# A change to a kernel

A Trainium2 kernel in raw Bass for eight cores. Each change is traced through the code before it is run; then its result is given, and at the end why.

## The inputs

From the reference program:

~~~python
D_MODEL = 1024
BATCH = 1
SEQ = 512
DEPTH = 1
HEAD_DIM = 64
SC_WIDTH = D_MODEL
SC_HEADS = SC_WIDTH // HEAD_DIM
SC_WIN = 3
SSM_WIDTH = D_MODEL
SSM_HEADS = SSM_WIDTH // HEAD_DIM
SSM_GROUPS = 2
SSM_STATE = 128
SSM_CONV = 4
SSM_CHUNK = 128
SSM_GN = SSM_GROUPS * SSM_STATE
SSM_CONV_DIM = SSM_WIDTH + 2 * SSM_GN
MIX_WIDTH = SC_WIDTH + SSM_WIDTH
IN_WIDTH = 3 * SC_WIDTH + SSM_WIDTH + SSM_CONV_DIM + SSM_HEADS
IN_SPLITS = [SC_WIDTH, 2 * SC_WIDTH, 3 * SC_WIDTH, 3 * SC_WIDTH + SSM_WIDTH,
             3 * SC_WIDTH + SSM_WIDTH + SSM_CONV_DIM]
PEER_HEADS = 8
PEER_NKEYS = 128
PEER_EXPERTS = PEER_NKEYS * PEER_NKEYS
PEER_TOPK = 16
PEER_DKEY = 256
PEER_HALF = PEER_DKEY // 2
PEER_BLOCK = 128
DEEPNORM_ALPHA = (2.0 * DEPTH) ** 0.25
DEEPNORM_BETA = (8.0 * DEPTH) ** -0.25
LN_EPS = 1e-5
RMS_EPS = 1e-6
kernel_name = "hymba_conv_ssd_peer_deepnorm_adaln"
_drawn_inputs = setup_inputs
def setup_inputs(seed: int = 0) -> dict:
    key = jax.random.key(seed)
    ks = jax.random.split(key, 24)
    f32 = jnp.float32
    nrm = lambda k, shp, s: jax.random.normal(k, shp, f32) * s
    dt0 = jnp.exp(jax.random.uniform(ks[9], (DEPTH, SSM_HEADS), f32, math.log(1e-3), math.log(1e-1)))
    return {
        "x": nrm(ks[0], (BATCH, SEQ, D_MODEL), 1.0),
        "c": nrm(ks[1], (BATCH, D_MODEL), 1.0),
        "w_cond": nrm(ks[2], (DEPTH, D_MODEL, 6 * D_MODEL), 0.2 * D_MODEL ** -0.5),
        "b_cond": nrm(ks[3], (DEPTH, 6 * D_MODEL), 0.02),
        "w_in": nrm(ks[4], (DEPTH, D_MODEL, IN_WIDTH), D_MODEL ** -0.5),
        "sc_conv_w": nrm(ks[5], (DEPTH, SC_WIN, SC_WIDTH), SC_WIN ** -0.5),
        "ssm_conv_w": nrm(ks[6], (DEPTH, SSM_CONV, SSM_CONV_DIM), SSM_CONV ** -0.5),
        "ssm_conv_b": nrm(ks[7], (DEPTH, SSM_CONV_DIM), 0.02),
        "dt_bias": dt0 + jnp.log(-jnp.expm1(-dt0)),
        "a_log": jnp.log(jax.random.uniform(ks[10], (DEPTH, SSM_HEADS), f32, 1.0, 16.0)),
        "d_skip": 1.0 + nrm(ks[11], (DEPTH, SSM_HEADS), 0.02),
        "sc_norm_w": 1.0 + nrm(ks[12], (DEPTH, SC_WIDTH), 0.02),
        "ssm_norm_w": 1.0 + nrm(ks[13], (DEPTH, SSM_WIDTH), 0.02),
        "w_out": nrm(ks[14], (DEPTH, MIX_WIDTH, D_MODEL), DEEPNORM_BETA * MIX_WIDTH ** -0.5),
        "ln1_g": 1.0 + nrm(ks[15], (DEPTH, D_MODEL), 0.02),
        "ln1_b": nrm(ks[16], (DEPTH, D_MODEL), 0.02),
        "w_query": nrm(ks[17], (DEPTH, D_MODEL, PEER_HEADS * PEER_DKEY), D_MODEL ** -0.5),
        "sub_keys1": nrm(ks[18], (DEPTH, PEER_HEADS, PEER_NKEYS, PEER_HALF), PEER_HALF ** -0.5),
        "sub_keys2": nrm(ks[19], (DEPTH, PEER_HEADS, PEER_NKEYS, PEER_HALF), PEER_HALF ** -0.5),
        "expert_u": nrm(ks[20], (DEPTH, PEER_EXPERTS, D_MODEL), D_MODEL ** -0.5),
        "expert_v": nrm(ks[21], (DEPTH, PEER_EXPERTS, D_MODEL), DEEPNORM_BETA),
        "ln2_g": 1.0 + nrm(ks[22], (DEPTH, D_MODEL), 0.02),
        "ln2_b": nrm(ks[23], (DEPTH, D_MODEL), 0.02),
    }
def setup_inputs(seed=0):
    import zlib
    import numpy as np
    out = dict(_drawn_inputs(seed))
    spreads = {}
    factors = {'d_skip': 2.868, 'ln2_g': 2.82, 'ln2_b': 2.909}
    for name, (base, spread) in spreads.items():
        noise = np.random.default_rng([zlib.crc32(name.encode()), seed]).standard_normal(out[name].shape)
        drawn = base * np.exp(spread * noise) if base else spread * noise
        out[name] = __import__('jax').numpy.asarray(drawn.astype(out[name].dtype))
    for name, factor in factors.items():
        out[name] = (out[name] * factor).astype(out[name].dtype)
    return out
~~~

## The kernel

This version passes the check below. Parts that the changes do not touch are left out, as marked.

~~~python
import math
from contextlib import ExitStack
import concourse.bass as bass
from concourse import mybir
F32 = mybir.dt.float32
F32R = mybir.dt.float32r
U32 = mybir.dt.uint32
ALU = mybir.AluOpType
ACT = mybir.ActivationFunctionType
AX_X = mybir.AxisListType.X
P = 128
CORES = 8
T, D = 512, 1024
TOK = T // CORES
WIN = T
OWN0 = WIN - TOK
KD = D // P
HD, SH, NG = 64, 16, 2
HPG = SH // NG
GW = HPG * HD
K_SC, K_SSM = 3, 4
SCR = TOK + K_SC - 1
KB = D // P
NXB = KB + NG
NXC = NXB + NG
C_COLS = TOK + K_SSM
PRIOR = 4
TT = PRIOR + 1
HEADS, TOPK, NKEYS = 8, 16, 128
HH = HEADS // 2
EXPERTS = NKEYS * NKEYS
LN_EPS, RMS_EPS = 1e-5, 1e-6
ALPHA = 2.0 ** 0.25
FLOOR = -3.0e38
RING = 10
EARLY = 4
C_RING = 4
CONSTS = 24
FIRST_PARAMS = 2
PARAMS = 9
SLOTS = 6
TILES = HH * TOPK
HALVED = 6
SC0 = NXC
Z0 = SC0 + 24
OUT0 = Z0 + 8
Q0 = OUT0 + 16
PIECES = Q0 + 4
UNITS = PIECES // 2 + 6
FIRST, SECOND, GATE1, SHIFT2, SCALE2, GATE2 = range(6)
AHEAD = 2 * KD
HELD_FROM = RING - AHEAD // 2
ORDER = (0, 1, 2, 3, 4, 5, 6, 10, 7, 11, 8, 9)
ROW_TILES = (2, 4, 34, 36)
XA_AFTER, KEYS_AFTER = 16, 29
def slot_of(n):
    return (n - EARLY) % RING
def use_of(n):
    return (n - EARLY) // RING + 1
def layer(nc, a, out):
    with ExitStack() as ctx:
        def sb(name, shape, dt=F32):
            return ctx.enter_context(nc.sbuf_tensor(name, shape, dt))
        def sem(name):
            return ctx.enter_context(nc.semaphore(name))
        banks = ctx.enter_context(nc.psum_tensor("banks", [P, 8, 512], F32))
        bank = [banks[:, i, :] for i in range(8)]
        raw = sb("weights", [P, RING, 2 * D])
        csum = sb("cond_sums", [P, 3, D])
        g1, g2 = sb("gate1_rows", [P, GW]), sb("gate2_rows", [P, GW])
        ident, ones, grp = sb("identity", [P, P]), sb("ones", [P, P]), sb("head_mean", [P, P])
        after, upto = sb("later_tokens", [P, P]), sb("tokens_up_to", [P, TOK])
        both, apart = sb("mean_of_halves", [P, P]), sb("half_difference", [P, P])
# ... lines 74 to 88 left out
        cum, ecum = sb("cums", [P, HPG]), sb("exp_cums", [P, HPG])
# ... lines 90 to 99 left out
        def region(*turns):
            def size(turn):
                return sum(4 * math.prod(shape[1:]) for _, shape, _ in turn)
            longest = max(range(len(turns)), key=lambda i: size(turns[i]))
            held = {}
            for i, turn in enumerate(turns):
                if i != longest:
                    with ExitStack() as passing:
                        held[i] = [passing.enter_context(nc.sbuf_tensor(*t)) for t in turn]
            held[longest] = [sb(*t) for t in turns[longest]]
            return [held[i] for i in range(len(turns))]
        (xT, early), \
            (xde, y, xtok, xdt, state, csb, prod, bsb, conv, ysq, ysc, rs, ymix, btm, cbm), \
            (uv,) = region(
                [("xT", [P, KD, WIN], F32), ("early_weights", [P, EARLY, 2 * D], F32)],
                [("x_weighted", [P, 2, D], F32), ("y", [P, GW], F32), ("x_tokens", [P, GW], F32),
                 ("x_dt", [P, GW], F32), ("state", [P, D], F32),
# ... lines 117 to 121 left out
        (xbT, cT), (keys, u2T, scores, qsb, qT, st, rest, val, idx, idf, tv, pos, pof, picks, gsum) = region(
            [("xb_channels", [P, NXB, WIN], F32), ("c_channels", [P, NG, TOK], F32)],
            [("keys", [P, 2 * HEADS, NKEYS], F32), ("u2_T", [P, KD, TOK], F32),
# ... lines 125 to 128 left out
             ("pair_index_f", [P, 2, TOPK], F32), ("picks", [P, 2, TOPK], F32), ("gate_sum", [P, 2], F32)])
        (craw,), (lnr, lnsrc) = region([("cond_raw", [P, C_RING, D], F32)],
                                       [("ln_rows", [P, 4, GW], F32), ("ln_row_halves", [NG, 4, GW], F32)])
        xd = sb("u2_twice", [P, D])
        (acc,), (xa,) = region([("conv_sums", [P, 2, WIN], F32)], [("residual", [P, GW], F32)])
        uo = sb("u1_own", [P, KD, SCR])
        (decay,), (dtr_rows,) = region([("decay", [P, HPG, TOK], F32)], [("dt_rows", [P, WIN], F32)])
        zs = xde[:, 0, 0:GW]
        dtr = dtr_rows[:, :]
        w_loaded = [sem(f"w_loaded{i}") for i in range(RING)]
        e_loaded = [sem(f"early_loaded{i}") for i in range(EARLY)]
        h_loaded = [sem(f"held_cond_loaded{i}") for i in range(AHEAD)]
        c_loaded = [sem(f"cond_loaded{i}") for i in range(C_RING)]
        x_loaded = [sem(f"xT_loaded{i}") for i in range(2)]
        gathered = [sem(f"gathered{i}") for i in range(SLOTS)]
        s = {n: sem(n) for n in (
            "c_in", "first_in", "par_in", "hrows_in", "b_gates_in", "row_mm", "row_out", "xa_in", "keys_in", "rows_in",
            "stored", "consts", "cact", "cond_used", "cond_mm", "cond_out", "tap", "gate_mm", "gate_out",
            "u1", "own", "piece", "queries",
            "conv", "xbc", "dtr_mm", "dtr_out", "dt_mm", "dt_x", "dt_exp", "dt_w", "dt_ln", "adt", "E_mm", "E_exp",
            "wgt", "cumrow_mm", "seg", "decay", "cum", "ecum", "z_out", "xt_mm", "xde", "bt_out", "st_mm", "state",
            "xo_mm", "xo_out", "xdt", "cb_mm", "cbm", "weights", "yoff_mm", "ydiag_mm", "yoff_out", "gated", "ysum",
            "yln", "yrstd", "ynorm", "yT_mm", "yT", "c_out", "prod", "b_out", "pT_mm", "bT_mm", "pT_out", "ysc",
            "ysq", "mean_mm", "mean_ln", "rstd", "sc_done", "xa_scaled",
            "stats", "var", "ln_ln", "ln_rstd", "shift", "normed", "zT_mm", "u2T", "dup_mm", "xd",
            "q_out", "qT_mm", "qT", "sc_mm", "scores", "shifted", "gexp", "eidx", "dot", "gelu", "diag", "tile_mm",
            "sum_mm", "pair_mm", "scaled", "chain")}
        def summed_at(p):
            return HALVED // 2 + p // 2 + 1 if p < HALVED else p + 1
        def cols(c):
            return slice(c * P, min((c + 1) * P, OWN0)) if c < PRIOR else slice(OWN0, WIN)
        def width(c):
            return cols(c).stop - cols(c).start
        def heads(ap):
            return ap.rearrange("p (h d) -> p h d", d=HD)
        def half(h):
            return slice(h * TOK, (h + 1) * TOK)
        def per_head(ap, n):
            return ap.unsqueeze(2).to_broadcast([n, ap.shape[1], HD])
        def unit(n):
            return early[:, n, :] if n < EARLY else raw[:, slot_of(n), :]
        def piece(q):
            return unit(q // 2)[:, (q % 2) * D:(q % 2 + 1) * D]
        def load_unit(eng, n):
            done = e_loaded[n] if n < EARLY else w_loaded[slot_of(n)]
            eng.dma_start(unit(n), a["w_all"][n]).then_inc(done, 16)
        def cond_unit(i):
            if i < AHEAD:
                return raw[:, HELD_FROM + i // 2, (i % 2) * D:(i % 2 + 1) * D]
            return craw[:, (i - AHEAD) % C_RING, :]
        def cond_signal(i):
            if i < AHEAD:
                return h_loaded[i], 16
            return c_loaded[(i - AHEAD) % C_RING], 16 * ((i - AHEAD) // C_RING + 1)
        def load_cond(eng, first, n):
            for i in range(first, first + n):
                if i >= AHEAD + C_RING:
                    eng.wait_ge(s["cond_used"], i - C_RING + 1)
                eng.dma_start(cond_unit(i), a["w_cond"][i]).then_inc(cond_signal(i)[0], 16)
        def unit_wait(eng, n):
            if n < EARLY:
                eng.wait_ge(e_loaded[n], 16)
            else:
                eng.wait_ge(w_loaded[slot_of(n)], 16 * use_of(n))
        with nc.Block() as block:
            @block.sync
            def _(sp):
                sp.dma_start(cact[:, 0, :], a["cT"]).then_inc(s["c_in"], 16)
                def load_x(h):
                    ks = slice(4 * h, 4 * h + 4)
                    sp.dma_start(xT[:, ks, :], a["xT"][:, ks, :]).then_inc(x_loaded[h], 16)
                load_cond(sp, 0, KD)
                load_x(0)
                load_unit(sp, 0)
                load_unit(sp, 1)
                load_cond(sp, KD, KD)
                load_x(1)
                for n in range(2, UNITS):
                    if n >= EARLY + RING:
                        sp.wait_ge(s["piece"], NXC if n - RING in (4, 5) else 2 * (n - RING) + 2)
                    elif n >= EARLY:
                        sp.wait_ge(s["cond_used"], AHEAD + 1 + 3 * (n - EARLY) // 2)
                    load_unit(sp, n)
                    if n == EARLY:
                        for g, which in ((g1, GATE1), (g2, GATE2)):
                            for h in range(2):
                                first = which * D + h * GW
                                sp.dma_start(g[half(h), :], a["b_cond"][0, first:first + GW].partition_broadcast(TOK))\
                                    .then_inc(s["b_gates_in"], 16)
                    if n == XA_AFTER:
                        sp.wait_ge(s["xbc"], NXC)
                        for h in range(2):
                            sp.dma_start(xa[half(h), :], a["x_own"][:, h * GW:(h + 1) * GW]).then_inc(s["xa_in"], 16)
                    if n == KEYS_AFTER:
                        sp.wait_ge(s["yoff_mm"], 1)
                        sp.dma_start(keys[:, :, :], a["keysT"]).then_inc(s["keys_in"], 16)
                sp.wait_ge(s["cond_used"], 6 * KD)
                for r, name in enumerate(("ln1_g", "ln1_b", "ln2_g", "ln2_b")):
                    for h in range(2):
                        sp.dma_start(lnsrc[h:h + 1, r, :], a[name][:, h * GW:(h + 1) * GW]).then_inc(s["rows_in"], 16)
                sp.wait_ge(s["scaled"], 1)
                sp.dma_start(out[:, 0:GW], xa[half(0), :]).then_inc(s["stored"], 16)
                sp.wait_ge(s["stored"], 32)
            @block.gpsimd
            def _(pool):
                links = [0]
                def const(ins):
                    links[0] += 1
                    ins.then_inc(s["consts"], 1)
                    pool.wait_ge(s["consts"], links[0])
                for t, v in ((ident, 0.0), (ones, 1.0), (after, 1.0), (grp, 0.0)):
                    const(pool.memset(t[:, :], v))
                const(pool.memset(upto[:, :], 1.0))
                const(pool.memset(dtb[:, :, :, :], 0.0))
                const(pool.memset(dtr_rows[:, :], 0.0))
                for h in range(2):
                    const(pool.memset(grp[h * HD:(h + 1) * HD, h * HD:(h + 1) * HD], 1.0 / HD))
                const(pool.affine_select(out=ident[:, :], in_=ident[:, :], compare_op=ALU.not_equal, fill=1.0, base=0,
                                         pattern=[[-1, P]], channel_multiplier=1))
                const(pool.affine_select(out=after[:, :], in_=after[:, :], compare_op=ALU.is_gt, fill=0.0, base=0,
                                         pattern=[[-1, P]], channel_multiplier=1))
                for h in range(2):
                    const(pool.affine_select(out=upto[half(h), :], in_=upto[half(h), :], compare_op=ALU.is_ge, fill=0.0,
                                             base=0, pattern=[[1, TOK]], channel_multiplier=-1))
                const(pool.memset(half_of[:, :], 1.0))
                const(pool.affine_select(out=half_of[:, :], in_=half_of[:, :], compare_op=ALU.is_ge, fill=0.0, base=0,
                                         pattern=[[1, P]], channel_multiplier=-TOK))
                const(pool.affine_select(out=half_of[:, :], in_=half_of[:, :], compare_op=ALU.is_ge, fill=0.0,
                                         base=TOK - 1, pattern=[[-1, P]], channel_multiplier=TOK))
                const(pool.tensor_tensor(sel[:, :], ident[:, 0:TOK], ident[:, TOK:P], ALU.add))
                twice = sel[:, :].unsqueeze(1).to_broadcast([P, 2, TOK])
                const(pool.tensor_scalar(both[:, :].rearrange("p (h t) -> p h t", h=2), twice, 0.5, None, ALU.mult))
                for h, sign in enumerate((1.0, -1.0)):
                    const(pool.tensor_scalar(apart[half(h), :], both[half(h), :], sign, None, ALU.mult))
                const(pool.tensor_tensor(sel_dt[:, :], ident[:, 0:SH], ident[:, 32:32 + SH], ALU.add))
                const(pool.tensor_tensor(sel_dt[:, :], sel_dt[:, :], ident[:, 64:64 + SH], ALU.add))
                const(pool.tensor_tensor(sel_dt[:, :], sel_dt[:, :], ident[:, 96:96 + SH], ALU.add))
                const(pool.iota(iota[:, :], [[1, TOPK]], base=0, channel_multiplier=0,
                                allow_small_or_imprecise_dtypes=True))
                assert links[0] == CONSTS
                pool.wait_ge(s["cond_used"], AHEAD)
                load_cond(pool, AHEAD, 6 * KD - AHEAD)
                for i in range(TILES):
                    j, k = i // TOPK, i % TOPK
                    if k % 8 == 0:
                        pool.wait_ge(s["eidx"], 2 * j + k // 8 + 1)
                    if i >= SLOTS:
                        pool.wait_ge(s["tile_mm"], i - SLOTS + 1)
                    pool.indirect_dma_start(uv[:, i % SLOTS, :], None, a["uv"],
                                            bass.IndirectOffsetOnAxis(ap=eidx[:, j, k:k + 1], axis=0))\
                        .then_inc(gathered[i % SLOTS], 16)
            @block.scalar
            def _(act):
                for tile, name in ((bcond[:, :], "b_condT"), (halo[:, :, :], "halo")):
                    act.dma_start(tile, a[name]).then_inc(s["first_in"], 16)
                act.wait_ge(s["c_in"], 16)
                act.activation(cact[:, 1, :], cact[:, 0, :], ACT.Silu).then_inc(s["cact"], 1)
                act.wait_ge(s["cond_used"], KD)
                for tile, name in ((wdt[:, :, :], "w_dt"), (ssw[:, :, :], "ssm_conv_wT"), (ssb[:, :], "ssm_conv_bT"),
                                   (valid[:, :], "valid"), (scw[:, :, :], "sc_conv_wT"), (scn[:, :], "sc_norm_wT"),
# ... lines 289 to 295 left out
                def pieces_done(n):
                    act.wait_ge(s["piece"], n)
                def last_tap(p, m):
                    n = WIN if m < NXB else TOK
                    first = 0 if m < NXB else C_COLS - TOK
                    act.activation(acc[:, p % 2, 0:n], bank[m % HALVED][:, first:first + n], ACT.Copy,
                                   scale=ssw[:, m, K_SSM - 1:K_SSM]).then_inc(s["tap"], 1)
                def silu(p, m):
                    act.wait_ge(s["conv"], p + 1)
                    o = xbT[:, m, :] if m < NXB else cT[:, m - NXB, :]
                    act.activation(o, acc[:, p % 2, 0:WIN if m < NXB else TOK], ACT.Silu, bias=ssb[:, m:m + 1])\
                        .then_inc(s["xbc"], 1)
# ... lines 308 to 327 left out
                def bt_copy(c):
                    act.wait_ge(s["xt_mm"], c + 1)
                    if c:
                        act.wait_ge(s["st_mm"], c)
                    act.activation(btm[0:width(c), :], bank[7][0:width(c), 256:512], ACT.Copy).then_inc(s["bt_out"], 1)
                act.preload_act_table_set("natural_log_exp_and_others")
                act.wait_ge(s["E_mm"], 1)
                act.wait_ge(s["cum"], 1)
                act.activation(expE[:, :, :], bank[7][:, 128:128 + PRIOR * SH]
                               .rearrange("p (c h) -> p c h", h=SH), ACT.Exp).then_inc(s["E_exp"], 1)
                act.activation(ecum[:, :], bank[7][:, 192:192 + HPG], ACT.Exp).then_inc(s["ecum"], 1)
                act.wait_ge(s["seg"], 1)
                act.activation(decay[:, :, :], decay[:, :, :], ACT.Exp).then_inc(s["decay"], 1)
                def sc_rstd(h):
                    act.wait_ge(s["mean_mm"], h + 1)
                    if h:
                        act.wait_ge(s["sc_done"], h)
                    r2 = rs[:, :, :].rearrange("p j t -> p (j t)")
                    act.activation(r2, bank[(6, 2)[h]][:, 0:4 * TOK], ACT.Ln, bias=eps[:, 0:1]).then_inc(s["mean_ln"], 1)
                    act.wait_ge(s["mean_ln"], h + 1)
                    act.activation(r2, r2, ACT.Exp, scale=-0.5).then_inc(s["rstd"], 1)
                def sc_square(h):
                    act.wait_ge(s["ysc"], h + 1)
                    act.activation(ysq[:, :, :], ysc[:, :, :], ACT.Square).then_inc(s["ysq"], 1)
                def c_copy(h):
                    if h:
                        act.wait_ge(s["prod"], h)
                    act.activation(csb[:, :], bank[(2, 6)[h]][0:SCR, :], ACT.Copy).then_inc(s["c_out"], 1)
                def b_copy(h):
                    if h:
                        act.wait_ge(s["bT_mm"], h)
                    act.activation(bsb[:, :], bank[6][:, :], ACT.Copy).then_inc(s["b_out"], 1)
# ... lines 360 to 391 left out
                def ln_rstd(i):
                    act.wait_ge(s["var"], i + 1)
                    act.activation(rstd[:, i:i + 1], var[:, i:i + 1], ACT.Ln, bias=eps[:, 1:2]).then_inc(s["ln_ln"], 1)
                    act.wait_ge(s["ln_ln"], i + 1)
                    act.activation(rstd[:, i:i + 1], rstd[:, i:i + 1], ACT.Exp, scale=-0.5).then_inc(s["ln_rstd"], 1)
# ... lines 397 to 400 left out
                def queries_out(j):
                    if j == 0:
                        act.wait_ge(s["piece"], PIECES)
                    else:
                        act.wait_ge(s["queries"], j)
                        act.wait_ge(s["qT_mm"], j)
                    act.activation(qsb[:, :], bank[1][:, :], ACT.Copy).then_inc(s["q_out"], 1)
                def queries_T_out(j):
                    act.wait_ge(s["qT_mm"], j + 1)
                    if j:
                        act.wait_ge(s["sc_mm"], j)
                    act.activation(qT[:, :, :], bank[7][:, 256:512].rearrange("p (m t) -> p m t", t=TOK), ACT.Copy)\
                        .then_inc(s["qT"], 1)
                def scores_out(j):
                    act.wait_ge(s["sc_mm"], j + 1)
                    act.activation(scores[:, j, :], bank[0][:, 0:2 * NKEYS], ACT.Copy).then_inc(s["scores"], 1)
                def gate_exp(j):
                    act.wait_ge(s["shifted"], j + 1)
                    act.activation(gates[:, j, :], gates[:, j, :], ACT.Exp, accum_out=gsum[:, 0:1]).then_inc(s["gexp"], 1)
# ... lines 420 to 450 left out
            def _(dve):
                links = [0]
                def link(ins):
                    links[0] += 1
                    ins.then_inc(s["chain"], 1)
                    dve.wait_ge(s["chain"], links[0])
                link(dve.memset(eps[:, 0:1], RMS_EPS))
                link(dve.memset(eps[:, 1:2], LN_EPS))
                def cond_units(first, n):
                    for i in range(first, first + n):
# ... lines 461 to 463 left out
                        if k == 0 and g >= 3:
                            dve.wait_ge(*((s["cond_mm"], 1), (s["cond_mm"], 2), (s["gate_mm"], 2))[g - 3])
                        if k == 0:
                            ins = dve.tensor_scalar(o, w, cact[:, 1, 0:1], None, ALU.mult)
                        else:
                            ins = dve.scalar_tensor_tensor(out=o, in0=w, scalar=cact[:, 1, k:k + 1], in1=o,
                                                           op0=ALU.mult, op1=ALU.add)
                        ins.then_inc(s["cond_used"], 1)
                        dve.wait_ge(s["cond_used"], i + 1)
                def half_columns(h):
                    dve.wait_ge(s["cond_mm"], h + 1)
                    dve.wait_ge(s["first_in"], 16 * FIRST_PARAMS)
                    o, summed, b = (t[:, 0:2 * KD].rearrange("p (a k) -> p a k", a=2)[:, :, 4 * h:4 * h + 4]
                                    for t in (cond, bank[7], bcond))
                    dve.tensor_tensor(o, summed, b, ALU.add).then_inc(s["cond_out"], 1)
                    dve.wait_ge(s["cond_out"], h + 1)
                    link(dve.tensor_scalar(o[:, 1, :], o[:, 1, :], 1.0, None, ALU.add))
                def gate_rows(g, n, o):
                    dve.wait_ge(s["b_gates_in"], 64)
                    dve.wait_ge(s["gate_mm"], n)
                    dve.scalar_tensor_tensor(out=g[:, :], in0=o[:, :], scalar=1.0, in1=g[:, :],
                                             op0=ALU.add, op1=ALU.add).then_inc(s["gate_out"], 1)
# ... lines 486 to 508 left out
                def dt_before_exp():
                    dve.wait_ge(s["hrows_in"], 48)
                    dve.wait_ge(s["dt_mm"], 1)
                    b7 = bank[7][:, 48:48 + TT * SH].rearrange("p (c h) -> p c h", h=SH)
                    link(dve.tensor_tensor(dtb[:, 0], b7, hrows[:, 0:1, :].to_broadcast([P, TT, SH]), ALU.add))
                    link(dve.tensor_scalar(dtb[:, 5], dtb[:, 0], -1.0, None, ALU.mult))
                    dve.tensor_tensor(dtb[:, 1], dtb[:, 0], dtb[:, 5], ALU.min).then_inc(s["dt_x"], 2)
                def dt_before_log():
                    dve.wait_ge(s["dt_exp"], 2)
                    dve.tensor_scalar(dtb[:, 3], dtb[:, 2], 1.0, None, ALU.add).then_inc(s["dt_w"], 1)
                    dve.wait_ge(s["dt_w"], 1)
# ... lines 520 to 536 left out
                def segments():
                    dve.wait_ge(s["cumrow_mm"], 1)
                    link(dve.tensor_tensor(decay[:, :, :], bank[0][:, :].rearrange("p (h t) -> p h t", t=TOK),
                                           cum[:, :].unsqueeze(2).to_broadcast([P, HPG, TOK]), ALU.subtract))
                    dve.tensor_scalar(decay[:, :, :], decay[:, :, :], 0.0, None, ALU.min).then_inc(s["seg"], 1)
                units = (0, 1, 0, 1, 0, 2, 1, 2, 1, 2, 2, 0)
# ... lines 543 to 549 left out
                    elif p == 8:
                        dt_before_log()
                        dt_end()
                gate_rows(g1, 2, bank[6])
                dve.wait_ge(s["E_mm"], 1)
                dve.tensor_copy(cum[:, :], bank[7][:, 192:192 + HPG]).then_inc(s["cum"], 1)
                dve.wait_ge(s["cum"], 1)
                segments()
                dve.wait_ge(s["E_exp"], 1)
                dve.tensor_tensor(wgt[:, :, :], dt[:, 0:PRIOR, :], expE[:, :, :], ALU.mult).then_inc(s["wgt"], 1)
                dve.wait_ge(s["wgt"], 1)
                def fold_scale():
                    dve.wait_ge(s["cond_mm"], 3)
                    link(dve.scalar_tensor_tensor(out=cond[:, 32:40], in0=bank[3][:, 32:40], scalar=1.0, in1=bcond[:, 32:40],
                                                  op0=ALU.add, op1=ALU.add))
                    dve.tensor_tensor(fold[:, 0, :], ln1c[:, 0, :], cond[:, 32:40], ALU.mult)
                    link(dve.tensor_tensor(fold[:, 1, :], ln1c[:, 1, :], cond[:, 32:40], ALU.mult))
                def fold_shift():
                    dve.wait_ge(s["cond_mm"], 4)
                    link(dve.tensor_tensor(cond[:, 24:32], bank[7][:, 24:32], bcond[:, 24:32], ALU.add))
                    link(dve.tensor_tensor(fold[:, 1, :], fold[:, 1, :], cond[:, 24:32], ALU.add))
                def x_weighted(c):
                    dve.wait_ge(s["xt_mm"], c + 1)
                    if c == 0:
                        dve.wait_ge(s["own"], 1)
                        dve.wait_ge(s["piece"], SC0)
                    if c >= 2:
                        dve.wait_ge(s["st_mm"], c - 1)
                    n = width(c)
                    for g in range(NG):
                        ins = dve.tensor_tensor(heads(xde[0:n, c % 2, g * GW:(g + 1) * GW]), heads(bank[g][0:n, :]),
                                                per_head(wgt[0:n, c, g * HPG:(g + 1) * HPG], n), ALU.mult)
                    ins.then_inc(s["xde"], 1)
                def product(h):
                    dve.wait_ge(s["piece"], SC0 + 12 * h + 8)
                    dve.wait_ge(s["c_out"], h + 1)
                    if h:
                        dve.wait_ge(s["pT_mm"], h)
                    dve.tensor_tensor(prod[:, :], bank[(3, 2)[h]][0:SCR, :], csb[:, :], ALU.mult).then_inc(s["prod"], 1)
# ... lines 589 to 605 left out
                def short_norm(h):
                    dve.wait_ge(s["rstd"], h + 1)
                    dve.wait_ge(s["ysq"], h + 1)
                    w = scn[:, 4 * h:4 * h + 4].unsqueeze(2).to_broadcast([P, 4, TOK])
                    link(dve.tensor_tensor(ysc[:, :, :], ysc[:, :, :], w, ALU.mult))
                    dve.tensor_tensor(ymix[:, 4 * h:4 * h + 4, :], ysc[:, :, :], rs[:, :, :], ALU.mult)\
                        .then_inc(s["sc_done"], 1)
# ... lines 613 to 633 left out
                cond_units(41, 1)
                dve.wait_ge(s["ecum"], 1)
                dve.wait_ge(s["yoff_mm"], 1)
                dve.tensor_tensor(heads(y[:, :]), heads(bank[4][:, :]), per_head(ecum[:, :], P), ALU.mult)\
# ... lines 638 to 661 left out
                def half_stats(i, rows):
                    link(dve.bn_stats(stats[:, i, :], rows))
                    dve.bn_aggr(mv[:, i, :], stats[:, i, :]).then_inc(s["stats"], 1)
                def variance(i):
                    dve.wait_ge(s["pair_mm"], i + 1)
                    link(dve.tensor_copy(mvd[:, i, :], bank[5][:, 0:3]))
                    dve.scalar_tensor_tensor(out=var[:, i:i + 1], in0=mvd[:, i, 2:3], scalar=mvd[:, i, 2:3],
                                             in1=mvd[:, i, 1:2], op0=ALU.mult, op1=ALU.add).then_inc(s["var"], 1)
                def mean_shift(i):
                    dve.wait_ge(s["ln_rstd"], i + 1)
                    dve.scalar_tensor_tensor(out=shift[:, i:i + 1], in0=mvd[:, i, 0:1], scalar=-1.0,
                                             in1=rstd[:, i:i + 1], op0=ALU.mult, op1=ALU.mult).then_inc(s["shift"], 1)
# ... lines 674 to 682 left out
                def by_step(ap, i):
                    return ap.rearrange("p (h j) t -> p h j t", h=2)[:, :, 2 * i:2 * i + 2, :]
# ... lines 685 to 692 left out
                def by_set(ap):
                    return ap.rearrange("p (w n) -> p w n", n=NKEYS)
                def best_keys(j, picks8, source):
                    for w in range(2):
                        ins = dve.max(val[:, w, picks8], source[:, w, :])
                    link(ins)
                    for w in range(2):
                        ins = dve.max_index(idx[:, w, picks8], val[:, w, picks8], source[:, w, :])
                    link(ins)
                    link(dve.tensor_copy(idf[:, :, picks8], idx[:, :, picks8]))
                def pair_sums(n):
                    square = [P, n, n]
                    link(dve.tensor_tensor(st[:, 0:n * n].rearrange("p (k b) -> p k b", b=n),
                                           val[:, 0, 0:n].unsqueeze(2).to_broadcast(square),
                                           val[:, 1, 0:n].unsqueeze(1).to_broadcast(square), ALU.add))
# ... lines 708 to 729 left out
                def search_first(j):
                    dve.wait_ge(s["scores"], j + 1)
                    best_keys(j, FIRST8, by_set(scores[:, j, :]))
                    pair_sums(8)
                    best_pairs(j, FIRST8, st[:, 0:64], 8)
                def search_keys(j):
                    for w in range(2):
                        ins = dve.match_replace(by_set(rest[:, :])[:, w, :], val[:, w, FIRST8], by_set(scores[:, j, :])[:, w, :],
                                                FLOOR)
                    link(ins)
                    best_keys(j, LAST8, by_set(rest[:, :]))
                    pair_sums(TOPK)
                def search_last(j):
                    link(dve.match_replace(st[:, :], tv[:, FIRST8], st[:, :], FLOOR))
                    best_pairs(j, LAST8, st[:, :], TOPK)
                    dve.tensor_tensor(gates[:, j, :], tv[:, :], tv[:, 0:1].to_broadcast([P, TOPK]), ALU.subtract)\
                        .then_inc(s["shifted"], 1)
                def gate_end(j):
                    dve.wait_ge(s["gexp"], j + 1)
                    link(dve.reciprocal(gsum[:, 1:2], gsum[:, 0:1]))
                    link(dve.tensor_scalar(gates[:, j, :], gates[:, j, :], gsum[:, 1:2], None, ALU.mult))
# ... lines 751 to 754 left out
                def act_of_token(i):
                    if i % TOPK == 0:
                        gate_end(i // TOPK)
                    dve.wait_ge(s["gelu"], i + 1)
                    if i >= 2:
                        dve.wait_ge(s["tile_mm"], i - 1)
                    dve.tensor_scalar(diag[:, i % 2, :], sel[:, :], acol[:, i:i + 1],
                                      gates[:, i // TOPK, i % TOPK:i % TOPK + 1], ALU.mult, ALU.mult)\
                        .then_inc(s["diag"], 1)
# ... lines 764 to 786 left out
                link(dve.tensor_tensor(xa[:, :], g2[:, :], xa[:, :], ALU.add))
                half_stats(1, xa[:, :])
                dve.wait_ge(s["row_out"], 4)
                variance(1)
                link(dve.scalar_tensor_tensor(out=g2[:, :], in0=xa[:, :], scalar=mvd[:, 1, 0:1], in1=lnr[:, 2, :],
                                              op0=ALU.subtract, op1=ALU.mult))
                dve.wait_ge(s["ln_rstd"], 2)
                dve.scalar_tensor_tensor(out=xa[:, :], in0=g2[:, :], scalar=rstd[:, 1:2], in1=lnr[:, 3, :],
                                         op0=ALU.mult, op1=ALU.add).then_inc(s["scaled"], 1)
            @block.tensor
            def _(pe):
                pe.wait_ge(s["consts"], CONSTS)
                def cond_columns(g, o=7):
                    pe.wait_ge(s["cond_used"], KD * (g + 1))
                    for i in range(KD):
                        c = (i // 4) * KD + 4 * g + i % 4 if g < GATE1 else KD * g + i
                        ins = pe.matmul(bank[o][:, c:c + 1], csum[:, g % 3, i * P:(i + 1) * P], ones[:, 0:1],
                                        start=True, stop=True)
                    ins.then_inc(s["cond_mm"], 1)
                def gate_halves(g, o):
                    pe.wait_ge(s["cond_used"], KD * (g + 1))
                    for h in range(2):
                        pe.matmul(o[half(h), :], ones[:, 0:TOK], csum[:, g % 3, h * GW:(h + 1) * GW],
                                  start=True, stop=True).then_inc(s["gate_mm"], 1)
                def half_tiles(q, tiles=(0, 1)):
                    unit_wait(pe, q // 2)
# ... lines 813 to 822 left out
                def xbc_tile(m):
                    unit_wait(pe, m // 2)
                    pe.wait_ge(s["conv"], m - HALVED + 1)
                    ts = slice(0, WIN) if m < NXB else slice(WIN - C_COLS, WIN)
                    for k in range(KD):
                        ins = pe.matmul(bank[m % HALVED][:, 0:ts.stop - ts.start], piece(m)[:, k * P:(k + 1) * P],
                                        xT[:, k, ts], start=(k == 0), stop=(k == KD - 1))
                    ins.then_inc(s["piece"], 1)
                def token_pieces(q0, o, rows):
                    for i in range(4):
                        unit_wait(pe, (q0 + i) // 2)
                        for kk in range(2):
                            k = 2 * i + kk
                            ins = pe.matmul(o[0:rows, :], uo[:, k, SCR - rows:], piece(q0 + i)[:, kk * 512:(kk + 1) * 512],
                                            start=(k == 0), stop=(k == KD - 1))
                        ins.then_inc(s["piece"], 1)
                def paired_unit(n, o, left, k0):
                    unit_wait(pe, n)
                    for kk in range(4):
                        ins = pe.matmul(o[half(kk % 2), :], left[:, k0 + kk, :], unit(n)[:, kk * 512:(kk + 1) * 512],
                                        start=(k0 + kk < 2), stop=(k0 + kk >= KD - 2))
                    return ins
                def gate_units(i, done):
                    for h in range(2):
                        unit_wait(pe, Z0 // 2 + 2 * h + i)
                    for kk in range(4):
                        k = 4 * i + kk
                        for h in range(2):
                            ins = pe.matmul(bank[6][half(h), :], uo[:, k, SCR - TOK:],
                                            unit(Z0 // 2 + 2 * h + i)[:, kk * 512:(kk + 1) * 512],
                                            start=(k == 0), stop=(k == KD - 1))
                    ins.then_inc(s["piece"], done)
                def paired_pieces(q0, o):
                    for i in range(2):
                        paired_unit(q0 // 2 + i, o, uo[:, :, SCR - TOK:], 4 * i).then_inc(s["piece"], 2)
                def dt_rows():
                    pe.wait_ge(s["par_in"], 16 * PARAMS)
                    for k in range(KD):
                        first = 32 * (k % 4)
                        ins = pe.matmul(bank[6][first:first + SH, :], wdt[:, k, :], xT[:, k, :], start=(k < 4), stop=(k >= 4))
                    ins.then_inc(s["dtr_mm"], 1)
                def dt_tokens():
                    pe.wait_ge(s["dtr_out"], 1)
                    for c in range(PRIOR):
                        pe.matmul(bank[7][:, 48 + c * SH:48 + (c + 1) * SH], dtr[:, c * P:(c + 1) * P], sel_dt[:, :],
                                  start=True, stop=True)
                    for h in range(2):
                        ins = pe.matmul(bank[7][half(h), 48 + PRIOR * SH:48 + TT * SH], dtr[:, OWN0:], sel_dt[:, :],
                                        start=True, stop=True)
                    ins.then_inc(s["dt_mm"], 1)
# ... lines 873 to 889 left out
                def decay_rows():
                    pe.wait_ge(s["conv"], ORDER.index(6) + 1)
                    for r in range(HPG):
                        for g in range(NG):
                            h = g * HPG + r
                            ins = pe.matmul(bank[0][half(g), r * TOK:(r + 1) * TOK],
                                            adt[0:TOK, PRIOR, h:h + 1].to_broadcast([TOK, TOK]), upto[0:TOK, :],
                                            start=True, stop=True)
                    ins.then_inc(s["cumrow_mm"], 1)
# ... lines 899 to 917 left out
                def x_tokens(c):
                    pe.wait_ge(s["xbc"], NXC)
                    if c:
                        pe.wait_ge(s["xde"], c)
                        pe.wait_ge(s["bt_out"], c)
                    else:
                        pe.wait_ge(s["seg"], 1)
                        pe.wait_ge(s["cum"], 1)
                        pe.wait_ge(s["E_exp"], 1)
                        pe.wait_ge(s["ecum"], 1)
                    n = width(c)
                    for j in range(KB):
                        pe.transpose(bank[j // 4][0:n, (j % 4) * P:(j % 4 + 1) * P], xbT[:, j, cols(c)], ident[:, :])
                    for g in range(NG):
                        ins = pe.transpose(bank[7][0:n, 256 + g * P:256 + (g + 1) * P], xbT[:, KB + g, cols(c)], ident[:, :])
                    ins.then_inc(s["xt_mm"], 1)
                def state_sum(c):
                    if c == 0:
                        pe.wait_ge(s["conv"], NXC)
                    pe.wait_ge(s["xde"], c + 1)
                    pe.wait_ge(s["bt_out"], c + 1)
                    n = width(c)
                    for g in range(NG):
                        ins = pe.matmul(bank[4 + g][:, :], btm[0:n, g * P:(g + 1) * P], xde[0:n, c % 2, g * GW:(g + 1) * GW],
                                        start=(c == 0), stop=(c == PRIOR - 1))
                    ins.then_inc(s["st_mm"], 1)
                def own_tokens():
                    pe.wait_ge(s["xde"], PRIOR)
                    for j in range(4):
                        for g in range(NG):
                            ins = pe.matmul(bank[0][half(g), j * P:(j + 1) * P], xbT[:, 4 * g + j, OWN0:], ident[:, :],
                                            start=True, stop=True)
                    ins.then_inc(s["xo_mm"], 1)
                    pe.wait_ge(s["bt_out"], PRIOR)
                    pe.wait_ge(s["xbc"], NXC)
                    for g in range(NG):
                        ins = pe.matmul(bank[7][half(g), 256:256 + TOK], xbT[:, KB + g, OWN0:], cT[:, g, :],
                                        start=True, stop=True)
                    ins.then_inc(s["cb_mm"], 1)
                def product_T(h):
                    pe.wait_ge(s["prod"], h + 1)
                    for j in range(4):
                        ins = pe.transpose(bank[2][:, j * SCR:(j + 1) * SCR], prod[:, j * P:(j + 1) * P],
                                           ident[0:SCR, 0:SCR])
                    ins.then_inc(s["pT_mm"], 1)
                def b_T(h):
                    pe.wait_ge(s["b_out"], h + 1)
                    for j in range(4):
                        ins = pe.matmul(bank[3][:, j * TOK:(j + 1) * TOK], bsb[:, j * P:(j + 1) * P], sel[:, :],
                                        start=True, stop=True)
                    ins.then_inc(s["bT_mm"], 1)
                def head_means(h):
                    pe.wait_ge(s["b_out"], h + 1)
                    pe.wait_ge(s["ysq"], h + 1)
                    pe.matmul(bank[(6, 2)[h]][:, 0:4 * TOK], grp[:, :], ysq[:, :, :].rearrange("p j t -> p (j t)"),
                              start=True, stop=True).then_inc(s["mean_mm"], 1)
                pe.wait_ge(s["own"], 1)
                pe.wait_ge(s["conv"], ORDER.index(8) + 1)
                token_pieces(SC0, bank[2], SCR)
                decay_rows()
                pe.wait_ge(s["conv"], ORDER.index(9) + 1)
                token_pieces(SC0 + 4, bank[3], SCR)
                x_tokens(0)
                pe.wait_ge(s["gate_out"], 1)
                paired_pieces(SC0 + 8, bank[6])
                state_sum(0)
                x_tokens(1)
                product_T(0)
                b_T(0)
                token_pieces(SC0 + 12, bank[6], SCR)
                state_sum(1)
                x_tokens(2)
                pe.wait_ge(s["c_out"], 2)
                head_means(0)
                pe.wait_ge(s["pT_out"], 1)
# ... lines 993 to 1001 left out
                for g in range(NG):
                    ins = pe.matmul(bank[4][half(g), :], cT[:, g, :], state[:, g * GW:(g + 1) * GW], start=True, stop=True)
                ins.then_inc(s["yoff_mm"], 1)
                pe.wait_ge(s["ysc"], 1)
# ... lines 1006 to 1009 left out
                for r in range(HPG):
                    for g in range(NG):
                        ins = pe.matmul(bank[0][half(g), r * HD:(r + 1) * HD], decay[half(g), r, :],
                                        xdt[half(g), r * HD:(r + 1) * HD], start=True, stop=True)
                ins.then_inc(s["ydiag_mm"], 1)
                pe.wait_ge(s["b_out"], 2)
# ... lines 1016 to 1018 left out
                def out_unit(n):
                    unit_wait(pe, OUT0 // 2 + n)
                    pe.wait_ge(*((s["sc_done"], 1), (s["sc_done"], 2), (s["yT"], 1), (s["yT"], 2))[n // 2])
                    for p in range(2):
                        for h in range(2):
                            ins = pe.matmul(bank[4][half(h), :], ymix[:, 2 * n + p, :],
                                            unit(OUT0 // 2 + n)[:, p * D + h * GW:p * D + (h + 1) * GW],
                                            start=(n + p == 0), stop=(n == KD - 1 and p == 1))
                    ins.then_inc(s["piece"], 2)
                pe.wait_ge(s["yoff_out"], 1)
                for n in range(KD):
                    out_unit(n)
                    if n == 2:
                        pe.wait_ge(s["ynorm"], 1)
                        for j in range(4):
                            ins = pe.transpose(bank[0][:, j * P:(j + 1) * P], y[:, j * P:(j + 1) * P], ident[:, :])
                        ins.then_inc(s["yT_mm"], 1)
                def halves_together(i):
                    pe.wait_ge(s["stats"], i + 1)
                    pe.matmul(bank[5][:, 0:2], both[:, :], mv[:, i, :], start=True, stop=True)
                    pe.matmul(bank[5][:, 2:3], apart[:, :], mv[:, i, 0:1], start=True, stop=True).then_inc(s["pair_mm"], 1)
                cond_columns(SCALE2, 3)
                halves_together(0)
                cond_columns(SHIFT2)
                pe.wait_ge(s["normed"], 1)
                for j in range(4):
                    ins = pe.transpose(bank[6 * (j // 2)][:, j % 2 * P:(j % 2 + 1) * P], xa[:, j * P:(j + 1) * P], ident[:, :])
                    if j % 2:
                        ins.then_inc(s["zT_mm"], 1)
                def queries(j):
                    if j:
                        pe.wait_ge(s["q_out"], j)
                    for i in range(2):
                        unit_wait(pe, Q0 // 2 + 2 * j + i)
                    for i in range(2):
                        if not j:
                            pe.wait_ge(s["u2T"], i + 1)
                        for u in range(2):
                            for p in range(2):
                                kk = 2 * i + p
                                ins = pe.matmul(bank[1][half(p), :], u2T[:, 4 * u + kk, :],
                                                unit(Q0 // 2 + 2 * j + u)[:, kk * 512:(kk + 1) * 512],
                                                start=(i + u == 0), stop=(i + u == 2))
                    ins.then_inc(*((s["queries"], 1) if j else (s["piece"], 4)))
                def transposed_queries(j):
                    pe.wait_ge(s["q_out"], j + 1)
                    if j:
                        pe.wait_ge(s["qT"], j)
                    for m in range(4):
                        o, q = bank[7][:, 256 + m * TOK:256 + (m + 1) * TOK], qsb[:, m * P:(m + 1) * P]
                        ins = pe.matmul(o, q, sel[:, :], start=True, stop=True)
                    ins.then_inc(s["qT_mm"], 1)
                def key_scores(j):
                    pe.wait_ge(s["keys_in"], 16)
                    pe.wait_ge(s["qT"], j + 1)
                    if j:
                        pe.wait_ge(s["scores"], j)
                    for h in range(2):
                        for w in range(2):
                            ins = pe.matmul(bank[0][half(h), w * NKEYS:(w + 1) * NKEYS],
                                            qT[:, 2 * h + w, :], keys[:, 2 * (j + HH * h) + w, :],
                                            start=True, stop=True)
                    ins.then_inc(s["sc_mm"], 1)
# ... lines 1082 to 1120 left out
    def columns(v):
        return v.reshape(-1, P).T
    def chunks(w, k):
        return w.reshape(-1, k, P, w.shape[1] // 512, 512).transpose(3, 0, 2, 1, 4).reshape(-1, P, k * 512)
# ... lines 1125 to 1152 left out
    for core in range(CORES):
# ... lines 1154 to 1161 left out
def kernel(**inputs):
# ... lines 1163 to 1167 left out
    a = {n: nc.dram_tensor("in_" + n, v.shape, F32, kind="ExternalInput").ap() for n, v in {**shared, **own[0]}.items()}
    out = nc.dram_tensor("out", (TOK, D), F32, kind="ExternalOutput").ap()
# ... lines 1170 to 1174 left out
~~~

## The check

Each version is built for the chip and then run in the instruction-level simulator with its race detector on. The run must end, and the outputs must be finite and agree with the reference within bounds. A version can fail by a data race, a semaphore race, a deadlock, NaN or inf, wrong values, a read of memory that it has not written, or a refusal by the build. The simulator fills memory that was never written with NaN and refuses most reads of bytes that still belong to an earlier tile.

## Change 1, to the kernel above

~~~diff
--- before.py
+++ after.py
@@ -32,9 +32,9 @@
 LN_EPS, RMS_EPS = 1e-5, 1e-6
 ALPHA = 2.0 ** 0.25
 FLOOR = -3.0e38
-RING = 10
+RING = 8
 EARLY = 4
-C_RING = 4
+C_RING = 8
 CONSTS = 24
 FIRST_PARAMS = 2
 PARAMS = 9
@@ -49,7 +49,6 @@
 UNITS = PIECES // 2 + 6
 FIRST, SECOND, GATE1, SHIFT2, SCALE2, GATE2 = range(6)
 AHEAD = 2 * KD
-HELD_FROM = RING - AHEAD // 2
 ORDER = (0, 1, 2, 3, 4, 5, 6, 10, 7, 11, 8, 9)
 ROW_TILES = (2, 4, 34, 36)
 XA_AFTER, KEYS_AFTER = 16, 29
@@ -139,6 +138,7 @@
         e_loaded = [sem(f"early_loaded{i}") for i in range(EARLY)]
         h_loaded = [sem(f"held_cond_loaded{i}") for i in range(AHEAD)]
         c_loaded = [sem(f"cond_loaded{i}") for i in range(C_RING)]
+        cp_loaded = [sem(f"cond_loaded_by_pool{i}") for i in range(C_RING)]
         x_loaded = [sem(f"xT_loaded{i}") for i in range(2)]
         gathered = [sem(f"gathered{i}") for i in range(SLOTS)]
         s = {n: sem(n) for n in (
@@ -174,12 +174,14 @@
             eng.dma_start(unit(n), a["w_all"][n]).then_inc(done, 16)
         def cond_unit(i):
             if i < AHEAD:
-                return raw[:, HELD_FROM + i // 2, (i % 2) * D:(i % 2 + 1) * D]
+                return raw[:, i // 2, (i % 2) * D:(i % 2 + 1) * D]
             return craw[:, (i - AHEAD) % C_RING, :]
         def cond_signal(i):
             if i < AHEAD:
                 return h_loaded[i], 16
-            return c_loaded[(i - AHEAD) % C_RING], 16 * ((i - AHEAD) // C_RING + 1)
+            if i < AHEAD + C_RING:
+                return c_loaded[i - AHEAD], 16
+            return cp_loaded[(i - AHEAD) % C_RING], 16 * ((i - AHEAD) // C_RING)
         def load_cond(eng, first, n):
             for i in range(first, first + n):
                 if i >= AHEAD + C_RING:
@@ -207,8 +209,10 @@
                     if n >= EARLY + RING:
                         sp.wait_ge(s["piece"], NXC if n - RING in (4, 5) else 2 * (n - RING) + 2)
                     elif n >= EARLY:
-                        sp.wait_ge(s["cond_used"], AHEAD + 1 + 3 * (n - EARLY) // 2)
+                        sp.wait_ge(s["cond_used"], 2 * slot_of(n) + 2)
                     load_unit(sp, n)
+                    if n == 2:
+                        load_cond(sp, AHEAD, C_RING)
                     if n == EARLY:
                         for g, which in ((g1, GATE1), (g2, GATE2)):
                             for h in range(2):
@@ -266,8 +270,7 @@
                 const(pool.iota(iota[:, :], [[1, TOPK]], base=0, channel_multiplier=0,
                                 allow_small_or_imprecise_dtypes=True))
                 assert links[0] == CONSTS
-                pool.wait_ge(s["cond_used"], AHEAD)
-                load_cond(pool, AHEAD, 6 * KD - AHEAD)
+                load_cond(pool, AHEAD + C_RING, 6 * KD - AHEAD - C_RING)
                 for i in range(TILES):
                     j, k = i // TOPK, i % TOPK
                     if k % 8 == 0:
@@ -559,13 +562,13 @@
                 dve.tensor_tensor(wgt[:, :, :], dt[:, 0:PRIOR, :], expE[:, :, :], ALU.mult).then_inc(s["wgt"], 1)
                 dve.wait_ge(s["wgt"], 1)
                 def fold_scale():
-                    dve.wait_ge(s["cond_mm"], 3)
+                    dve.wait_ge(s["cond_mm"], 4)
                     link(dve.scalar_tensor_tensor(out=cond[:, 32:40], in0=bank[3][:, 32:40], scalar=1.0, in1=bcond[:, 32:40],
                                                   op0=ALU.add, op1=ALU.add))
                     dve.tensor_tensor(fold[:, 0, :], ln1c[:, 0, :], cond[:, 32:40], ALU.mult)
                     link(dve.tensor_tensor(fold[:, 1, :], ln1c[:, 1, :], cond[:, 32:40], ALU.mult))
                 def fold_shift():
-                    dve.wait_ge(s["cond_mm"], 4)
+                    dve.wait_ge(s["cond_mm"], 3)
                     link(dve.tensor_tensor(cond[:, 24:32], bank[7][:, 24:32], bcond[:, 24:32], ALU.add))
                     link(dve.tensor_tensor(fold[:, 1, :], fold[:, 1, :], cond[:, 24:32], ALU.add))
                 def x_weighted(c):
@@ -796,6 +799,9 @@
             @block.tensor
             def _(pe):
                 pe.wait_ge(s["consts"], CONSTS)
+                def spare_products(n):
+                    for _ in range(n):
+                        pe.matmul(bank[2][:, :], ones[:, :], csum[:, SHIFT2 % 3, 0:512], start=True, stop=True)
                 def cond_columns(g, o=7):
                     pe.wait_ge(s["cond_used"], KD * (g + 1))
                     for i in range(KD):
@@ -977,6 +983,7 @@
                 decay_rows()
                 pe.wait_ge(s["conv"], ORDER.index(9) + 1)
                 token_pieces(SC0 + 4, bank[3], SCR)
+                cond_columns(SHIFT2)
                 x_tokens(0)
                 pe.wait_ge(s["gate_out"], 1)
                 paired_pieces(SC0 + 8, bank[6])
@@ -1037,14 +1044,16 @@
                     pe.wait_ge(s["stats"], i + 1)
                     pe.matmul(bank[5][:, 0:2], both[:, :], mv[:, i, :], start=True, stop=True)
                     pe.matmul(bank[5][:, 2:3], apart[:, :], mv[:, i, 0:1], start=True, stop=True).then_inc(s["pair_mm"], 1)
+                spare_products(1)
                 cond_columns(SCALE2, 3)
                 halves_together(0)
-                cond_columns(SHIFT2)
+                spare_products(2)
                 pe.wait_ge(s["normed"], 1)
                 for j in range(4):
                     ins = pe.transpose(bank[6 * (j // 2)][:, j % 2 * P:(j % 2 + 1) * P], xa[:, j * P:(j + 1) * P], ident[:, :])
                     if j % 2:
                         ins.then_inc(s["zT_mm"], 1)
+                spare_products(1)
                 def queries(j):
                     if j:
                         pe.wait_ge(s["q_out"], j)
~~~

### Trace

1. The diff in order.
   - `RING` goes 10→8 and `C_RING` 4→8; `HELD_FROM` is removed.
   - `cp_loaded` adds eight semaphores.
   - `cond_unit` puts held units in slots 0..7.
   - `cond_signal` splits the ring signals between `c_loaded` and `cp_loaded`.
   - SP waits `2 * slot_of(n) + 2`, and loads cond units 16..23 after unit 2.
   - Pool loads units 24..47 and loses its `cond_used` wait of 16.
   - `fold_scale` and `fold_shift` swap counts 4 and 3.
   - `spare_products` writes bank 2 in three places.
   - `cond_columns(SHIFT2)` moves ahead of `x_tokens(0)` and writes bank 7, columns 24..31.

2. Space. `raw` loses 2 × 2048 × 4 = 16,384 bytes per partition. The `craw` turn grows from 16,384 to 32,768 bytes, against an LN turn of 8192 + 8192 = 16,384. The region therefore gains 16,384 bytes, for a net change of zero.

3. Semaphores. The lists hold 8 + 4 + 16 + 8 + 8 + 2 + 6 = 52, and the dictionary holds about 102 names. The total of about 154 is below the 256 that the Trainium skill's overview gives.

4. Held slots. Cond units 0 and 1 lie in slot 0, and 14 and 15 in slot 7. Weight unit 4 takes slot 0 after `cond_used` 2, unit 7 takes slot 3 after 8, and unit 11 takes slot 7 after 16. Each count covers both old readers of its slot. Each held load has its own `h_loaded` semaphore.

5. Weight ring. Unit 12 replaces unit 4 and waits for `piece` 12, as does 13 for unit 5. This covers the permuted `ORDER`. Unit 14 replaces 6 at 14, unit 16 replaces 8 at 18, and unit 37 replaces 29 at 60.
   - Could SP block itself at `XA_AFTER`? Piece 18 comes from `token_pieces(SC0 + 4, ...)`, which uses units 8 and 9. After unit 16 the wait is for `xbc` 12, which needs only units 0..5.
   - After unit 29 the wait is for `yoff_mm`. The out units 22..29 have been issued by then. No ring cycle appears.

6. Cond ring. Units 16..23 go to `craw` slots 0..7, each with `c_loaded` at 16. Unit 24 uses slot 0 after `cond_used` 17 and signals `cp_loaded[0]` at 16×1. Unit 32 waits for 25 and signals 32. Unit 40 waits for 33 and signals 48, and unit 47 signals `cp_loaded[7]` at 48. SP and Pool never increment one semaphore together, and a second DMA on one `cp_loaded` follows the use of the first. The consuming lines in `cond_units` are partly left out. The helper values are consistent.

7. Fold counts. The increments of `cond_mm` are now FIRST 1, SECOND 2, SHIFT2 3 and SCALE2 4, so `fold_scale` at 4 and `fold_shift` at 3 name the right products. Columns 24..31 must survive in bank 7. `x_tokens` and `own_tokens` write from column 256, and a start flag clears bits over the bank, not data. The printed later writers leave those columns alone.

8. Spare products. They read `csum` slot 0 and write bank 2, legal operands of 512 fp32 columns. `out_unit` has waited for `sc_done` 2, so the ACT read of bank 2 in `sc_rstd(1)` is finished before the first one. Any later user of bank 2 is in left-out lines, so nothing is concluded there.

9. The moved columns. PE now runs `token_pieces(SC0 + 4, bank[3], SCR)`, then `cond_columns(SHIFT2)`, then `x_tokens(0)`. The moved call's only wait is `cond_used` ≥ 8×4 = 32. Its eight matmuls write bank 7 on all partitions.
   - Bank 7 also has readers at this stage: ACT's `expE` from columns 128..191, ACT's `ecum` from 192..199, and DVE's copy into `cum`.
   - `x_tokens(0)` protects its own writes with waits on `seg`, `cum`, `E_exp` and `ecum`. These now come after the moved writes.

10. Does `cond_used` 32 imply that those reads have ended? Both half-column groups are needed before the convolutions, so DVE enters the `units` loop with at least 16. The tuple sums to 12, which gives at least 28 on leaving.
   - If 32 is reached only after the printed `wgt` block, DVE has already met `cum` 1 and `E_exp` 1, which orders two of the three readers.
   - The third reader is `act.activation(ecum[:, :], bank[7][:, 192:192 + HPG], ACT.Exp)`. It follows the `E_exp` increment on ACT and signals `ecum`. DVE's printed wait on `ecum` stands much later, after `cond_units(41, 1)`, and units 28..31 come before that.
   - If 32 were already reached inside the loop, `expE` would be exposed too.

11. Could another PE wait close it? `conv` 11 and 12 concern earlier ACT taps. `own` 1 has its producer in lines left out. `decay_rows` waits for `conv` 7. The waits for units 6..9 depend on SP loads gated by `cond_used` values up to 12. None of the latter includes ACT's `ecum` instruction. A left-out DVE call such as `product(0)` could supply an order through `c_out`. However, `x_weighted(0)` carries the first guards for the reused region (`own` and `piece`), which suggests that it comes first.

12. The opposite placement of the DVE calls matters too. `x_weighted(0)` waits for `xt_mm` 1, and PE issues that only after the moved call. If units 28..31 followed `x_weighted(0)`, both engines would wait for ever. The call list is left out, so this remains a possible hang.

13. Disjoint columns do not make the accesses in step 9 safe. The Trainium skill's PSUM page says that TensorE writing while ScalarE reads one bank and quadrant is a collision, whatever the addresses. The ring, signal and fold edits close. The forecast is an unordered bank-7 access: the moved SHIFT2 matmuls against ACT's `ecum` read. A deadlock ranks second, and a left-out ordering call is the main way to a pass.

Verdict before the run: it fails with a data race (chance of passing: 36 in 100).

### Result

The version failed with a data race.

~~~text
PsumBankConflict: PSUM bank conflict (core 0): PE WRITE(banks) and the earlier DVE READ(banks) both use PSUM bank 7, partitions 0-31, and nothing orders them: the earlier instruction is DVE instruction #112 and engine PE is only synchronized with DVE instructions through #110.
Prior Instruction I-1129 : DVE TensorCopy wait:S[E_mm]>=1 out=[dt.float32@cums_set:[[8, 128], [1, 8]]] in=[dt.float32@banks_set+3776:[[4096, 128], [1, 8]]]  update:S[cum]++1
Current Instruction I-2147 :  PE Matmult wait:S[cond_used]>=32 out=[dt.float32@banks_set+3608:[[4096, 128], [1, 1]]] in=[dt.float32@ones_set:[[128, 128], [1, 1]], dt.float32@cond_sums_set:[[3072, 128], [1, 128]]] start_tensor_calc=True stop_tensor_calc=True tile_size=(128, 128) tile_position=(0, 0) 
~~~

## Trying a fix

Step 9 found it. PE's Matmult at offset 3608 (bank 7, column 24) waits only for cond_used 32, and PE knows DVE only through #110, from its earlier wait for `conv` 12; DVE #112 is the `cum` copy at 3776 (column 192). The four guards of `x_tokens(0)` have to precede the moved call.

~~~diff
--- before.py
+++ after.py
@@ -984,4 +984,6 @@
                 pe.wait_ge(s["conv"], ORDER.index(9) + 1)
                 token_pieces(SC0 + 4, bank[3], SCR)
+                for n in ("seg", "cum", "E_exp", "ecum"):
+                    pe.wait_ge(s[n], 1)
                 cond_columns(SHIFT2)
                 x_tokens(0)
~~~

The waits end the reads of bank 7 by DVE and ACT before column 24 is written. They add no hang: `x_tokens(0)` already asks for the same four counts, with only the cond_used 32 and `xbc` 12 waits between, and no increment of those matmuls feeds them. What remains is a fault the first one hid, most likely a reader of bank 2 in left-out lines that `spare_products` overruns. That keeps the chance below certainty. Chance of passing: 80 in 100.

The patched version passed the check.

The pass confirms that the bank-7 waits order the reported pair, and no fault showed behind it; the patched version was not run on a chip. "The four guards of `x_tokens(0)` have to precede the moved call" asks too much: `seg` guards `decay`'s read of bank 0, which SHIFT2 does not write. The patch cures the fault and keeps the early call, but it also orders the call after `segments()`, which this fault does not require.

## Why change 1 failed

The Trainium skill's PSUM page gives the deciding rule: two engines on one bank and quadrant must be ordered, whatever the columns. Before the change, the call stood after the `out_unit` loop, and PE had by then met the waits on `cum`, `E_exp` and `ecum` inside `x_tokens(0)`.

By the same page, an overlap on a chip raises `PSUM_COLLISION` and mostly gives the reader wrong data. Whether the two accesses would overlap there was not run.

The trace in hindsight. The trace reached the real mechanism and forecast a data race on bank 7, but it settled on another reader. Steps 9 and 10 decided it, and they hold: the moved writes came before the guards, and `cond_used` 32 does not imply that the reads have ended.

Step 13 forecast ACT's `ecum` read; the message names DVE's `cum` copy, which step 9 had listed. The ACT reads were not reported; by the printed code the moved call had no wait that covers them.

Step 10's case of 32 reached only after the `wgt` block did not occur. The hang that step 12 held possible is absent: the patched version keeps the call before `x_tokens(0)` and ends. Step 8 left the later users of bank 2 open, and the pass shows no conflict there.

To carry over. When a PSUM write is moved earlier in an engine's program, list every access, read or write, that other engines make to the same bank and quadrant, and check that a wait still orders each against the write, even where the columns are disjoint. A count such as `cond_used` covers only what its engine had issued, or had waited for, before that increment.
